# A change to a kernel

A Trainium2 kernel in raw Bass. Each change is traced through the code before it is run; then its result is given, and at the end why.

## The inputs

From the reference program:

~~~python
D_MODEL = 2048
BATCH = 1
SEQ = 2048
DEPTH = 1
CHUNK = 64
MEM_TOKENS = 256
MIX_WIDTH = D_MODEL
A_HEAD_DIM = 64
A_WIDTH = MIX_WIDTH // 2
A_HEADS = A_WIDTH // A_HEAD_DIM
A_KV_HEADS = max(1, A_HEADS // 8)
A_GROUP = A_HEADS // A_KV_HEADS
A_KV_WIDTH = A_KV_HEADS * A_HEAD_DIM
WINDOW = 128
WINDOW_CHUNKS = WINDOW // CHUNK
A_KEYS = WINDOW_CHUNKS * CHUNK
CONV_WIDTH = MIX_WIDTH // 4
CONV_TAPS = 3
MEM_HEADS = 4
MEM_WIDTH = MIX_WIDTH - A_WIDTH - CONV_WIDTH
MEM_HEAD_DIM = MEM_WIDTH // MEM_HEADS
N_BUCKETS = 32
MAX_DISTANCE = WINDOW
EPS = 1e-6
SPLIT_SIZES = (A_WIDTH, A_KV_WIDTH, A_KV_WIDTH, A_WIDTH,
               CONV_WIDTH, CONV_WIDTH, CONV_WIDTH, CONV_WIDTH,
               MEM_WIDTH, MEM_WIDTH)
IN_WIDTH = sum(SPLIT_SIZES)
kernel_name = "hymba_style_swa_sink_shortconv_memxattn_layer"
_drawn_inputs = setup_inputs
def setup_inputs(seed: int = 0) -> dict:
    key = jax.random.key(seed)
    ks = jax.random.split(key, 16)
    f32 = jnp.float32
    x = jax.random.normal(ks[0], (BATCH, SEQ, D_MODEL), f32)
    mem = jax.random.normal(ks[1], (BATCH, MEM_TOKENS, D_MODEL), f32)
    ln_gain = 1.0 + 0.02 * jax.random.normal(ks[2], (DEPTH, D_MODEL), f32)
    w_in = jax.random.normal(ks[3], (DEPTH, D_MODEL, IN_WIDTH), f32) * D_MODEL ** -0.5
    q_norm_a = 1.0 + 0.02 * jax.random.normal(ks[4], (DEPTH, A_HEAD_DIM), f32)
    k_norm_a = 1.0 + 0.02 * jax.random.normal(ks[5], (DEPTH, A_HEAD_DIM), f32)
    sinks = 0.5 * jax.random.normal(ks[6], (DEPTH, A_HEADS), f32)
    conv_w = jax.random.normal(ks[7], (DEPTH, CONV_TAPS, CONV_WIDTH), f32) * CONV_TAPS ** -0.5
    mem_ln_gain = 1.0 + 0.02 * jax.random.normal(ks[8], (DEPTH, D_MODEL), f32)
    w_mem_kv = jax.random.normal(ks[9], (DEPTH, D_MODEL, 2 * MEM_WIDTH), f32) * D_MODEL ** -0.5
    q_norm_m = 1.0 + 0.02 * jax.random.normal(ks[10], (DEPTH, MEM_HEAD_DIM), f32)
    k_norm_m = 1.0 + 0.02 * jax.random.normal(ks[11], (DEPTH, MEM_HEAD_DIM), f32)
    w_out = jax.random.normal(ks[12], (DEPTH, MIX_WIDTH, D_MODEL), f32) * MIX_WIDTH ** -0.5
    rel_bias = 0.5 * jax.random.normal(ks[13], (N_BUCKETS, A_HEADS), f32)
    return {"x": x, "mem": mem, "ln_gain": ln_gain, "w_in": w_in,
            "q_norm_a": q_norm_a, "k_norm_a": k_norm_a, "sinks": sinks, "conv_w": conv_w,
            "mem_ln_gain": mem_ln_gain, "w_mem_kv": w_mem_kv, "q_norm_m": q_norm_m,
            "k_norm_m": k_norm_m, "w_out": w_out, "rel_bias": rel_bias}
def setup_inputs(seed=0):
    import zlib
    import numpy as np
    out = dict(_drawn_inputs(seed))
    spreads = {}
    factors = {'ln_gain': 4.698,
     'q_norm_a': 57.51,
     'k_norm_a': 49.679,
     'sinks': 8.0,
     'mem_ln_gain': 41.3,
     'q_norm_m': 40.006,
     'k_norm_m': 40.375,
     'rel_bias': 8.0}
    for name, (base, spread) in spreads.items():
        noise = np.random.default_rng([zlib.crc32(name.encode()), seed]).standard_normal(out[name].shape)
        drawn = base * np.exp(spread * noise) if base else spread * noise
        out[name] = __import__('jax').numpy.asarray(drawn.astype(out[name].dtype))
    for name, factor in factors.items():
        out[name] = (out[name] * factor).astype(out[name].dtype)
    return out
~~~

## The kernel

This version passes the check below. Parts that the changes do not touch are left out, as marked.

~~~python
import math
from contextlib import ExitStack
import numpy as np
import concourse.bass as bass
from concourse import mybir
F32 = mybir.dt.float32
F32R = mybir.dt.float32r
ALU = mybir.AluOpType
ACT = mybir.ActivationFunctionType
AX = mybir.AxisListType
P = 128
D = 2048
SEQ = 2048
MEM = 256
A_HEAD, A_KV = 64, 2
CHUNK = 64
KEYS = 2 * CHUNK
M_HEADS, M_HEAD = 4, 128
EPS = 1e-6
BUCKETS, MAX_DISTANCE = 32, 128
MASKED = -1e30
TOK = 512
GROUPS = SEQ // TOK
KT = D // P
TT = TOK // P
CHUNKS = TOK // CHUNK
SLOT = 1024
KV_SLOTS, SB_SLOTS = 4, 8
Q_A, KV_A, G_A, B_C, C_C, X_C, G_C, Q_M, G_M = 0, 1024, 1280, 2304, 2816, 3328, 3840, 4352, 4864
TOKEN_BLOCKS = ("KV", "QM", "QA0", "QA1")
BLOCKS = ["KV", "QM", "QA0", "QA1", "C", "X", "B"]
COLUMN = {"KV": KV_A, "QM": Q_M, "QA0": Q_A, "QA1": Q_A + 512, "C": C_C, "X": X_C, "B": B_C}
GATES = [G_A, G_A + 512, G_C, G_M]
FLOW_SLOTS = KV_SLOTS + SB_SLOTS * 6
GATE_SLOT0 = FLOW_SLOTS
OUT_SLOT0 = GATE_SLOT0 + 4 * SB_SLOTS
GROUP_SLOTS = OUT_SLOT0 + 4 * SB_SLOTS
MEM_SLOTS = 2 * SB_SLOTS
USES = len(BLOCKS) + 8
MEM_USES = 2
MEM_DONE = 2
DONE = 3 * USES
UNITS = 24
FLOW0 = KV_SLOTS + SB_SLOTS
NORM_AT = {FLOW0 + 0: 0, FLOW0 + 8: 1, FLOW0 + 16: 2}
SCALE_AT = {s + 1: kind for s, kind in NORM_AT.items()}
Q_TURN_AT = {FLOW0 + 2: 0, FLOW0 + 11: 1, FLOW0 + 20: 2}
FIRST_AT = [s + 1 for s in Q_TURN_AT]
K_TURN_SLOT = 6
SCORES_AT = {FIRST_AT[u // 8] + u % 8: u for u in range(UNITS)}
TURN_AT = {s + 1: u for s, u in SCORES_AT.items()}
VALUES_AT = {s + 2: u for s, u in SCORES_AT.items()}
CONV_AT = {FLOW0 + SB_SLOTS * 4 + b: b for b in range(4)}
LAST_SLOT = {}
_s = 0
for _j, _b in enumerate(BLOCKS):
    _s += KV_SLOTS if _b == "KV" else SB_SLOTS
    LAST_SLOT[_s - 1] = (_j, _b)
REL = KEYS + CHUNK - 1
ROW = REL + 1
X_LOAD_S, X_SQ_S, RESID_S, X_TURN_S = 0, 2, 3, 4
def bucket_one_hot():
    rel = np.arange(REL) - (KEYS - 1)
    half, exact = BUCKETS // 2, BUCKETS // 4
# ... lines 65 to 70 left out
def program(nc, x, mem, ln_gain, w_in, q_norm_a, k_norm_a, sinks, conv_w, mem_ln_gain, w_mem_kv,
            q_norm_m, k_norm_m, w_out, rel_bias, one_hot, bias_rows, out):
    x, mem, out = x[0], mem[0], out[0]
    w_in, w_mem_kv, w_out = w_in[0], w_mem_kv[0], w_out[0]
    ctx = ExitStack()
    with ctx:
        def sb(name, shape, dt=F32):
            return ctx.enter_context(nc.sbuf_tensor(name, shape, dt))
        def bank(name, shape):
            return ctx.enter_context(nc.psum_tensor(name, shape, F32))
        def sem(name):
            return ctx.enter_context(nc.semaphore(name))
# ... lines 83 to 101 left out
        probs = sb("probs", [P, 2, 512])
        pt_at = -(-nc.sbuf_base // 32) * 32
        probs_t = sb("probs_t", [P, 4, P])
        pt_hi = nc.alloc_sbuf_tensor_at("pt_hi", [P, 512], F32R, offset=pt_at)
        pt_lo = sb("pt_lo", [P, 512], F32R)
        ident = sb("ident", [P, P])
        minus_half = sb("minus_half", [P, 32])
        gain = sb("gain", [P, KT])
        mem_gain = sb("mem_gain", [P, KT])
        taps = sb("taps", [P, 3, 4])
        carry = sb("carry", [P, 4, 2])
        edge = sb("edge", [P, 3, 4])
        norm_in = sb("norm_in", [P, 4])
        key_gain = sb("key_gain", [P, 2])
        sink = sb("sink", [P, 8])
        neg_sink = sb("neg_sink", [P, 8])
# ... lines 118 to 134 left out
        rel_tab = sb("rel_tab", [BUCKETS, 16])
        acc = [bank(f"acc{b}", [P, 512]) for b in range(4)]
        ps_s = bank("ps_s", [P, 512])
        ps_t = bank("ps_t", [P, 512])
        ps_o = bank("ps_o", [P, 512])
        ps_z = bank("ps_z", [P, 512])
        c_dma = sem("c_dma")
        c_pool = sem("c_pool")
        c_dve = sem("c_dve")
        bias_mm = sem("bias_mm")
        bias_sb = sem("bias_sb")
        bias_out = sem("bias_out")
# ... lines 147 to 162 left out
        x_free = sem("x_free")
# ... lines 164 to 207 left out
        def sums_stand(eng, done, b, slots):
            if b < 3:
                eng.wait_ge(dense_done, done + b + 1)
            else:
                eng.wait_ge(slot_used, slots)
        QCOLS = {0: 16, 1: 32, 2: 32}
        CONV_STEPS = 3 * 4 + 4
        PAIR_ORDER = (0, 2, 1, 3)
        def pair_bank(p):
            return ps_s if p < 2 else ps_z
        def query_bank(b):
            return ps_s if b % 2 == 0 else ps_z
        def a_queries(a):
            return early[:, 4 * a:4 * a + 4, :].rearrange("p b t -> p (b t)").rearrange(
                "p (h c q) -> p h c q", h=2, c=CHUNKS)
        def q_blocks(kind):
            return slice(12, 16) if kind == 0 else slice(4 * kind - 4, 4 * kind)
        def first_rows(tile):
            if tile < 2:
                return (xt if tile == 0 else stage[:, :, :].rearrange("p a b -> p (a b)"))[:, :] \
                    .rearrange("p (k c) -> p k c", c=P)
            half = (ungated, early)[(tile - 2) // 2]
            at = MEM + P * ((tile - 2) % 2)
            return half[:, :, at:at + P]
        @block.sync
        def _(sp):
            def weights(slot_mod, count, first, src):
                if not first:
                    sp.wait_ge(lo_ready, count - 3)
                sp.dma_start(raw[:, slot_mod, :].rearrange("p (j c) -> p j c", c=src.shape[1]),
                             src.rearrange("(j p) c -> p j c", p=P)).then_inc(raw_in[slot_mod], 16)
            for s in range(4):
                weights(s, s, True, w_mem_kv[256 * s:256 * s + 256, 0:512])
            for s in range(4, MEM_SLOTS):
                weights(s % 4, s, False, w_mem_kv[256 * (s % 8):256 * (s % 8) + 256,
                                                  512 * (s // 8):512 * (s // 8) + 512])
            sp.wait_ge(bias_sb, 1)
            sp.dma_start(bias_rows[:, :, 0:REL],
                         probs[0:16, 0, 0:REL].unsqueeze(1).broadcast_to([16, CHUNK, REL])
                         ).then_inc(bias_out, 16)
            sp.wait_ge(bias_out, 16)
            for half in range(2):
                for pair in range(8):
                    sp.dma_start(bias[64 * half:64 * half + 64, pair, :],
                                 bass.AP(bias_rows.tensor, (2 * pair + half) * CHUNK * ROW + CHUNK - 1,
                                         [[ROW - 1, CHUNK], [1, KEYS]])).then_inc(bias_in, 16)
            with sp.Fori(0, GROUPS) as g:
                base = g * GROUP_SLOTS + MEM_SLOTS
                at = 0
                for name in BLOCKS:
                    c0 = COLUMN[name]
                    if name == "KV":
                        for s in range(KV_SLOTS):
                            weights(s, base + s, False, w_in[512 * s:512 * s + 512, c0:c0 + 256])
                        at += KV_SLOTS
                    else:
                        for s in range(SB_SLOTS):
                            weights(s % 4, base + at + s, False,
                                    w_in[256 * s:256 * s + 256, c0:c0 + 512])
                        at += SB_SLOTS
                for c0 in GATES:
                    for s in range(SB_SLOTS):
                        weights(s % 4, base + at + s, False,
                                w_in[256 * s:256 * s + 256, c0:c0 + 512])
                    at += SB_SLOTS
                with sp.Fori(0, 4) as n:
                    for s in range(SB_SLOTS):
                        weights(s % 4, base + OUT_SLOT0 + n * SB_SLOTS + s, False,
                                w_out[256 * s:256 * s + 256, bass.ds(n * 512, 512)])
            end = MEM_SLOTS + GROUPS * GROUP_SLOTS
            for s in range(2):
                weights(s, end + s, False, w_out[256 * s:256 * s + 256, 0:512])
            sp.wait_ge(lo_ready, end + 2)
        @block.gpsimd
        def _(pool):
            nc.gpsimd.memset(ident[:, :], 0.0).then_inc(c_pool, 1)
            nc.gpsimd.memset(minus_half[:, :], -0.5).then_inc(c_pool, 1)
            pool.wait_ge(c_pool, 2)
            nc.gpsimd.affine_select(out=ident[:, :], in_=ident[:, :], compare_op=ALU.not_equal,
                                    fill=1.0, base=0, pattern=[[-1, P]],
                                    channel_multiplier=1).then_inc(c_pool, 1)
            pool.wait_ge(c_pool, 3)
            def low(slot_mod, count):
                pool.wait_ge(hi_ready, count + 1)
                nc.gpsimd.tensor_tensor(w_lo[:, slot_mod % 2, :], raw[:, slot_mod, :],
                                        w_hi[:, slot_mod % 2, :].bitcast(F32),
                                        ALU.subtract).then_inc(lo_ready, 1)
            def rsqrt(dst, src, n, mean, mean_count, done):
                pool.wait_ge(mean, mean_count)
                nc.gpsimd.tensor_tensor(dst, src, minus_half[:, 0:n], ALU.pow).then_inc(done, 1)
            def x_item(tile):
                rsqrt(x_scale[:, :], x_mean[:, 1:2], 1, x_meaned, tile + 1, x_rstd)
            low(0, 0)
            low(1, 1)
            x_item(0)
            x_item(1)
            for s in range(MEM_SLOTS):
                low((s + 2) % 4, s + 2)
                if s < TT:
                    x_item(2 + s)
                if s == SB_SLOTS:
                    rsqrt(k_scale[:, :], k_mean[:, :], 8, k_meaned, 1, k_rstd)
            with pool.Fori(0, GROUPS) as g:
                base = g * GROUP_SLOTS + MEM_SLOTS
                for s in range(FLOW_SLOTS):
                    low((s + 2) % 4, base + s + 2)
                    if s == KV_SLOTS:
                        rsqrt(k_scale[:, :], k_mean[:, :], 8, k_meaned, g + 2, k_rstd)
                    if s in NORM_AT:
                        kind = NORM_AT[s]
                        n = QCOLS[kind]
                        rsqrt(q_scale[:, 0:n], q_mean[:, 0:n], n, q_meaned, g * 3 + kind + 1, q_rstd)
                with pool.Fori(0, 4) as n:
                    for s in range(SB_SLOTS):
                        low((s + 2) % 4, base + GATE_SLOT0 + n * SB_SLOTS + s + 2)
                with pool.Fori(0, 4) as n:
                    for s in range(SB_SLOTS):
                        low((s + 2) % 4, base + OUT_SLOT0 + n * SB_SLOTS + s + 2)
                        if s == X_SQ_S:
                            x_item(g * TT + n + 2 + TT)
        @block.scalar
        def _(act):
            n_const = [0]
            def const(dst, src):
                act.dma_start(dst, src, allow_slow_non_contiguous=True).then_inc(c_dma, 16)
                n_const[0] += 1
            def rows_in(tile, src):
                act.dma_start(first_rows(tile), src.rearrange("p (k c) -> p k c", c=P)
                              ).then_inc(first_in[tile], 16)
            rows_in(0, mem[0:P, :])
            rows_in(1, mem[P:2 * P, :])
            const(probs_t[0:BUCKETS, :, :].rearrange("p a b -> p (a b)")[:, 0:REL], one_hot)
            const(rel_tab[:, :], rel_bias)
            const(gain[:, :], ln_gain[0].rearrange("(k p) -> p k", p=P))
            const(mem_gain[:, :], mem_ln_gain[0].rearrange("(k p) -> p k", p=P))
            for t in range(3):
                const(taps[:, t, :], conv_w[0, t].rearrange("(b p) -> p b", p=P))
            for half in range(2):
                rows = slice(64 * half, 64 * half + 64)
                const(norm_in[rows, 0:1], q_norm_a[0].unsqueeze(1))
                const(norm_in[rows, 1:2], k_norm_a[0].unsqueeze(1))
                const(sink[rows, :], bass.AP(sinks.tensor, half, [[0, 64], [2, 8]]))
            const(norm_in[:, 2:3], q_norm_m[0].unsqueeze(1))
            const(norm_in[:, 3:4], k_norm_m[0].unsqueeze(1))
            assert n_const[0] == N_CONST
            for s in (exped, probs_t_ready, o_ready):
                act.sem_inc(s, 1)
            for b in (2, 3):
                act.sem_inc(bank_free[b], MEM_USES)
            act.sem_inc(out_stored, 1)
            for tile in range(2, 2 + TT):
                rows_in(tile, x[P * (tile - 2):P * (tile - 1), :])
            act.wait_ge(bias_mm, 1)
            nc.scalar.activation(probs[0:16, 0, 0:REL], ps_z[0:16, 0:REL],
                                 ACT.Copy).then_inc(bias_sb, 1)
            act.wait_ge(bias_sb, 1)
            def high(slot_mod, count, early_slot=False):
                act.wait_ge(raw_in[slot_mod], (count - slot_mod) * 4 + 16)
                if not early_slot:
                    act.wait_ge(slot_used, count - 1)
                nc.scalar.activation(w_hi[:, slot_mod % 2, :], raw[:, slot_mod, :],
                                     ACT.Copy).then_inc(hi_ready, 1)
            def x_load(i, src):
                act.wait_ge(x_turned, i * 4 + 8 + 4 * TT)
                act.dma_start(xt[:, :], src).then_inc(x_in, 16)
            def x_square(tile, rows):
                if not isinstance(tile, int) or tile:
                    act.wait_ge(x_summed, tile)
                for q in range(4):
                    if not isinstance(tile, int) or tile or q:
                        act.wait_ge(x_squares, tile * 4 + q)
                    nc.scalar.activation(ps_z[:, :].rearrange("p (k c) -> p k c", c=P),
                                         rows[:, 4 * q:4 * q + 4, :], ACT.Square,
                                         accum_out=x_sq[:, q:q + 1]).then_inc(x_squares, 1)
            def first_high(k):
                act.wait_ge(x_turned, 8 + k + 1)
                nc.scalar.activation(h_hi[:, k, :], turn_bank(k)[:, :], ACT.Copy,
                                     scale=gain[:, k:k + 1]).then_inc(x_hi, 1)
            def x_high(tile, q, dst, gains, cols):
                act.wait_ge(x_turned, tile * 4 + q + 1)
                for j in range(4):
                    k = 4 * q + j
                    hi = nc.scalar.activation(dst[:, k, cols], turn_bank(q)[:, j * P:j * P + P],
                                              ACT.Copy, scale=gains[:, k:k + 1])
                hi.then_inc(x_hi, 1)
            def turn_bank(q):
                return ps_s if q % 2 == 0 else ps_t
# ... lines 395 to 423 left out
            def softmax_exp(g, u):
                U = g * UNITS + u
# ... lines 426 to 441 left out
            def probs_t_copy(g, u):
                U = g * UNITS + u
# ... lines 444 to 465 left out
            def attention_out(g, u):
                U = g * UNITS + u
# ... lines 468 to 479 left out
                            ungated[64 * h:64 * h + 64, 4 * a:4 * a + 4, CHUNK * c:CHUNK * c + CHUNK],
                            o[64:128, :, h, :], ACT.Copy)
                    cp.then_inc(o_low, 1)
            act.wait_ge(c_dma, 16 * N_CONST)
            high(0, 0, True)
            high(1, 1, True)
            for tile in range(2):
                act.wait_ge(first_in[tile], 16)
                x_square(tile, first_rows(tile))
                for q in range(4):
                    x_high(tile, q, mix_hi, mem_gain, slice(P * tile, P * tile + P))
            for s in range(MEM_SLOTS):
                if s == SB_SLOTS - 1:
                    for m in range(2):
                        act.wait_ge(slot_used, SB_SLOTS) if m else act.wait_ge(dense_done, 1)
                        nc.scalar.activation(stage[:, 2 + m, :], acc[m][:, :],
                                             ACT.Copy).then_inc(bank_free[m], 1)
                if s == MEM_SLOTS - 1:
                    for m in range(2):
                        act.wait_ge(slot_used, MEM_SLOTS) if m else act.wait_ge(dense_done, 2)
                        nc.scalar.activation(mem_v[:, m, :], acc[m][:, :],
                                             ACT.Copy).then_inc(bank_free[m], 1)
                high((s + 2) % 4, s + 2)
                if s < TT:
                    act.wait_ge(first_in[2 + s], 16)
                    x_square(2 + s, first_rows(2 + s))
                if s >= SB_SLOTS:
                    first_high(2 * s - 16)
                    first_high(2 * s - 15)
            with act.Fori(0, GROUPS) as g:
                base = g * GROUP_SLOTS + MEM_SLOTS
                for s in range(FLOW_SLOTS):
# ... lines 512 to 562 left out
        def _(dve):
            dve.sem_inc(mix_lo_ready, 1)
            nc.vector.memset(keys[:, :, :], 0.0).then_inc(c_dve, 1)
            nc.vector.memset(v_carry[:, :], 0.0).then_inc(c_dve, 1)
            nc.vector.memset(carry[:, :, :], 0.0).then_inc(c_dve, 1)
            nc.vector.memset(prev_mask[:, :], MASKED).then_inc(unmasked, 1)
            dve.wait_ge(c_dma, 16 * N_CONST)
            nc.vector.scalar_tensor_tensor(out=key_gain[:, 0:1], in0=norm_in[:, 0:1],
                                           scalar=A_HEAD ** -0.5, in1=norm_in[:, 1:2],
                                           op0=ALU.mult, op1=ALU.mult).then_inc(c_dve, 1)
            nc.vector.scalar_tensor_tensor(out=key_gain[:, 1:2], in0=norm_in[:, 2:3],
                                           scalar=M_HEAD ** -0.5, in1=norm_in[:, 3:4],
                                           op0=ALU.mult, op1=ALU.mult).then_inc(c_dve, 1)
            nc.vector.tensor_scalar(neg_sink[:, :], sink[:, :], -1.0, None,
                                    ALU.mult).then_inc(c_dve, 1)
            dve.wait_ge(c_dve, N_DVE)
            def turn_bank(q):
                return ps_s if q % 2 == 0 else ps_t
            def x_norm(tile, rows):
                dve.wait_ge(x_squares, tile * 4 + 4)
                nc.vector.tensor_reduce(x_mean[:, 0:1], x_sq[:, :], AX.X,
                                        ALU.add).then_inc(x_summed, 1)
                dve.wait_ge(x_summed, tile + 1)
                nc.vector.tensor_scalar(x_mean[:, 1:2], x_mean[:, 0:1], 1.0 / D, EPS,
                                        ALU.mult, ALU.add).then_inc(x_meaned, 1)
                dve.wait_ge(x_rstd, tile + 1)
                nc.vector.tensor_scalar(rows, rows, x_scale[:, 0:1], None,
                                        ALU.mult).then_inc(x_scaled, 1)
            def first_low(k):
                dve.wait_ge(x_hi, 8 + k + 1)
                nc.vector.scalar_tensor_tensor(
                    out=h_lo[:, k, :], in0=turn_bank(k)[:, :], scalar=gain[:, k:k + 1],
                    in1=h_hi[:, k, :].bitcast(F32), op0=ALU.mult,
                    op1=ALU.subtract).then_inc(x_free, 1)
            def x_low(tile, q, lo, hi, gains, cols):
                dve.wait_ge(x_hi, tile * 4 + q + 1)
                for j in range(4):
                    k = 4 * q + j
                    last = nc.vector.scalar_tensor_tensor(
                        out=lo[:, k, cols], in0=turn_bank(q)[:, j * P:j * P + P],
                        scalar=gains[:, k:k + 1], in1=hi[:, k, cols].bitcast(F32),
                        op0=ALU.mult, op1=ALU.subtract)
                last.then_inc(x_free, 1)
            def key_norm(rows, sq, heads, width, count, raw_wait):
                raw_wait()
                nc.vector.tensor_tensor(sq, rows, rows, ALU.mult).then_inc(k_squared, 1)
                dve.wait_ge(k_squared, count)
                nc.vector.tensor_reduce(k_sq[:, :], sq.rearrange("p (h d) -> p h d", d=width), AX.X,
                                        ALU.add).then_inc(k_summed, 1)
                dve.wait_ge(k_summed, count)
                nc.vector.tensor_scalar(k_mean[:, :], k_sq[:, :], 1.0 / width, EPS,
                                        ALU.mult, ALU.add).then_inc(k_meaned, 1)
                dve.wait_ge(k_rstd, count)
                r = rows.rearrange("p (h d) -> p h d", d=width)
                nc.vector.tensor_tensor(r, r, k_scale[:, :].unsqueeze(2).broadcast_to([P, heads, width]),
                                        ALU.mult).then_inc(k_normed, 1)
            def keys_in(g):
                dve.wait_ge(k_turned, g + 3)
                nc.vector.tensor_copy(keys[:, :, 0:CHUNK],
                                      keys[:, :, TOK:TOK + CHUNK]).then_inc(k_ready, 1)
                dve.wait_ge(k_ready, g * 2 + 1)
                for a in range(A_KV):
                    for half in range(2):
                        last = nc.vector.tensor_scalar(
                            keys[64 * half:64 * half + 64, a, CHUNK:],
                            ps_t[64 * a:64 * a + 64, :], key_gain[64 * a:64 * a + 64, 0:1], None,
                            ALU.mult)
                last.then_inc(k_ready, 1)
# ... lines 631 to 647 left out
            def query_norms(g, kind):
                for b in range(4):
                    dve.wait_ge(bank_free[b], g * USES + MEM_USES + kind + 2)
                n = QCOLS[kind]
                q = ungated[:, q_blocks(kind), :]
                sq = early[:, q_blocks(kind), :]
                nc.vector.tensor_tensor(sq, q, q, ALU.mult).then_inc(q_squared, 1)
                dve.wait_ge(q_squared, g * 3 + kind + 1)
                nc.vector.tensor_reduce(
                    q_sq[:, 0:n], sq.rearrange("p t (h d) -> p (t h) d", h=n // 4), AX.X,
                    ALU.add).then_inc(q_summed, 1)
                dve.wait_ge(q_summed, g * 3 + kind + 1)
                nc.vector.tensor_scalar(q_mean[:, 0:n], q_sq[:, 0:n], n / 4 / 512, EPS,
                                        ALU.mult, ALU.add).then_inc(q_meaned, 1)
            def scale_queries(g, kind):
                n = QCOLS[kind]
                dve.wait_ge(q_rstd, g * 3 + kind + 1)
                q = ungated[:, q_blocks(kind), :].rearrange("p t (h d) -> p (t h) d", h=n // 4)
                nc.vector.tensor_tensor(q, q, q_scale[:, 0:n].unsqueeze(2).broadcast_to(
                    [P, n, 2048 // n]), ALU.mult).then_inc(q_normed, 1)
            def probs_low(g, u):
                dve.wait_ge(pt_high, g * 16 + u - 7)
                nc.vector.tensor_tensor(pt_lo[:, :], ps_t[:, :], pt_hi[:, :].bitcast(F32),
                                        ALU.subtract).then_inc(probs_t_ready, 1)
            def attention_sum(g, u):
                dve.wait_ge(o_low, g * 16 + u - 7)
                a, c = (u - 8) // 8, u % 8
                hi = ps_o[0:64, :].rearrange("p (b h q) -> p b h q", b=4, h=2)
                for h in range(2):
                    o = ungated[64 * h:64 * h + 64, 4 * a:4 * a + 4, CHUNK * c:CHUNK * c + CHUNK]
                    last = nc.vector.tensor_tensor(o, hi[:, :, h, :], o, ALU.add)
                last.then_inc(o_ready, 1)
            def softmax(g, u):
                U = g * UNITS + u
                A = g * 16 + u - 8
# ... lines 683 to 728 left out
                def link(ins, n):
                    ins.then_inc(conv_step, 1)
                    dve.wait_ge(conv_step, done + n)
# ... lines 732 to 741 left out
                def link(ins, n):
                    ins.then_inc(conv_step, 1)
                    dve.wait_ge(conv_step, done + n)
# ... lines 745 to 752 left out
            def evacuate(j, name, g, slots):
# ... lines 754 to 763 left out
                elif name == "B":
                    for b in range(4):
                        sums_stand(dve, done, b, slots)
                        y = ungated[:, 8 + b, :]
                        nc.vector.tensor_tensor(y, acc[b][:, :], y, ALU.mult).then_inc(bank_free[b], 1)
            for tile in range(2):
                x_norm(tile, first_rows(tile))
                for q in range(4):
                    x_low(tile, q, mix_lo, mix_hi, mem_gain, slice(P * tile, P * tile + P))
            for tile in range(2, 2 + TT):
                x_norm(tile, first_rows(tile))
            def mem_raw():
                for m in range(2):
                    dve.wait_ge(bank_free[m], 1)
            key_norm(stage[:, 2:4, :].rearrange("p m c -> p (m c)"),
                     xt[:, 0:1024], 8, M_HEAD, 1, mem_raw)
            for k in range(12):
                first_low(k)
            for half in range(2):
                dve.wait_ge(k_turned, half + 1)
                nc.vector.tensor_scalar(mem_k[:, :, P * half:P * half + P],
                                        (ps_t if half == 0 else ps_o)[:, :].rearrange(
                                            "p (h k) -> p h k", h=4),
                                        key_gain[:, 1:2], None, ALU.mult).then_inc(mem_ready, 1)
            for k in range(12, KT):
                first_low(k)
            dve.wait_ge(bias_in, 16 * 16)
            with dve.Fori(0, GROUPS) as g:
                base = g * GROUP_SLOTS + MEM_SLOTS
                for s in range(FLOW_SLOTS):
# ... lines 794 to 796 left out
                        def kv_raw():
                            dve.wait_ge(v_hi, g * 4 + 4)
                        key_norm(stage[:, 2, :], stage[:, 3, :], 8, A_HEAD, g + 2, kv_raw)
                    if s == K_TURN_SLOT:
                        keys_in(g)
                    if s in SCALE_AT:
                        scale_queries(g, SCALE_AT[s])
                    if s in NORM_AT:
                        query_norms(g, NORM_AT[s])
                    if s in VALUES_AT and VALUES_AT[s] >= 8:
                        attention_sum(g, VALUES_AT[s])
                    if s in TURN_AT and TURN_AT[s] >= 8:
                        probs_low(g, TURN_AT[s])
                    if s in SCORES_AT:
                        softmax(g, SCORES_AT[s])
                    if s in CONV_AT:
                        if CONV_AT[s] == 0:
                            for b in range(4):
                                dve.wait_ge(bank_free[b], g * USES + MEM_USES + 6)
# ... lines 816 to 819 left out
                with dve.Fori(0, 4) as n:
                    for b in range(4):
                        G = g * 16 + n * 4 + b
# ... lines 823 to 833 left out
                    for b in range(4):
                        G = g * 16 + n * 4 + b
# ... lines 836 to 852 left out
        def _(pe):
            pe.sem_inc(turned, 2)
            pe.sem_inc(valued, 1)
            pe.wait_ge(c_dma, 16 * N_CONST)
            pe.wait_ge(c_pool, 3)
            pe.wait_ge(c_dve, N_DVE)
            nc.tensor.matmul(ps_z[0:16, 0:REL], rel_tab[:, :],
                             probs_t[0:BUCKETS, :, :].rearrange("p a b -> p (a b)")[:, 0:REL],
                             start=True, stop=True).then_inc(bias_mm, 1)
            def split_product(dst, st, mv, first, last):
                nc.tensor.matmul(dst, st[0], mv[0], start=first, stop=False)
                nc.tensor.matmul(dst, st[0], mv[1], start=False, stop=False)
                return nc.tensor.matmul(dst, st[1], mv[0], start=False, stop=last)
# ... lines 866 to 878 left out
            def token_slot(s, slots, par, count, uses, hi, lo, tiles):
                per = KT // slots
                width = SLOT // per
                pe.wait_ge(lo_ready, count + 1)
                for t in range(tiles):
                    if s == 0 and uses is not None:
                        pe.wait_ge(bank_free[t], uses)
                    for kk in range(per):
                        k, c = per * s + kk, width * kk
                        last = split_product(
                            acc[t][:, 0:width], (hi[:, k, P * t:P * t + P], lo[:, k, P * t:P * t + P]),
                            (w_hi[:, par, c:c + width], w_lo[:, par, c:c + width]),
                            k == 0, k == KT - 1)
                    if s == slots - 1 and t < tiles - 1:
                        last.then_inc(dense_done, 1)
                last.then_inc(slot_used, 1)
            def turn_bank(q):
                return ps_s if q % 2 == 0 else ps_t
            def x_turn(tile, q, rows, early_quad=False):
                pe.wait_ge(x_scaled, tile + 1)
                if not early_quad:
                    pe.wait_ge(x_free, tile * 4 + q - 1)
                for j in range(4):
                    last = nc.tensor.transpose(turn_bank(q)[:, j * P:j * P + P],
                                               rows[:, 4 * q + j, :], ident[:, :])
                last.then_inc(x_turned, 1)
            def first_turn(k):
                pe.wait_ge(x_scaled, 2 + TT)
                pe.wait_ge(x_free, 8 + k - 1)
                if k == 13:
                    pe.wait_ge(mem_ready, 1)
                for t in range(TT):
                    last = nc.tensor.transpose(turn_bank(k)[:, t * P:t * P + P],
                                               first_rows(2 + t)[:, k, :], ident[:, :])
                last.then_inc(x_turned, 1)
# ... lines 914 to 947 left out
            def turn_probs(g, u):
                U = g * UNITS + u
# ... lines 950 to 957 left out
            def values(g, u):
                U = g * UNITS + u
# ... lines 960 to 977 left out
            def turn_keys(g):
                pe.wait_ge(k_normed, g + 2)
                pe.wait_ge(probs_t_ready, g * UNITS + 1)
                pe.wait_ge(x_free, g * 16 + 24)
                for t in range(TT):
                    last = nc.tensor.transpose(ps_t[:, P * t:P * t + P],
                                               stage[:, 2, P * t:P * t + P], ident[:, :])
                last.then_inc(k_turned, 1)
            pe.wait_ge(bias_sb, 1)
            for tile in range(2):
                for q in range(4):
                    x_turn(tile, q, first_rows(tile), tile == 0 and q < 2)
            pe.wait_ge(x_free, 8)
            for s in range(MEM_SLOTS):
                token_slot(s % 8, SB_SLOTS, s % 2, s, 1 if s == 8 else None, mix_hi, mix_lo, 2)
                if s >= SB_SLOTS:
                    first_turn(2 * s - 16)
                    first_turn(2 * s - 15)
                if s == SB_SLOTS + 5:
                    pe.wait_ge(k_normed, 1)
                    pe.wait_ge(x_free, 8 + 12)
                    for half in range(2):
                        for h in range(M_HEADS):
                            last = nc.tensor.transpose(
                                (ps_t if half == 0 else ps_o)[:, P * h:P * h + P],
                                stage[:, 2 + half, P * h:P * h + P], ident[:, :])
                        last.then_inc(k_turned, 1)
            pe.wait_ge(mem_ready, 2)
            with pe.Fori(0, GROUPS) as g:
                base = g * GROUP_SLOTS + MEM_SLOTS
                at = 0
                for j, name in enumerate(BLOCKS):
                    uses = g * USES + MEM_USES + j
                    for s in range(KV_SLOTS if name == "KV" else SB_SLOTS):
                        if at == 0:
                            pe.wait_ge(x_free, g * 16 + 23)
                        if at == KV_SLOTS - 1:
                            pe.wait_ge(x_free, g * 16 + 24)
                        if name == "KV":
                            token_slot(s, KV_SLOTS, at % 2, base + at, uses, h_hi, h_lo, TT)
                        elif name in TOKEN_BLOCKS:
# ... lines 1019 to 1044 left out
                                   g * USES + n + MEM_USES + len(BLOCKS) + 4, mix_hi, mix_lo, TT)
                        if s >= X_TURN_S:
                            x_turn(tile, s - X_TURN_S, xt[:, :].rearrange("p (k c) -> p k c", c=P))
N_CONST = 15
N_DVE = 6
_INS = ["x", "mem", "ln_gain", "w_in", "q_norm_a", "k_norm_a", "sinks", "conv_w", "mem_ln_gain",
        "w_mem_kv", "q_norm_m", "k_norm_m", "w_out", "rel_bias"]
def kernel(**inputs):
    import concourse.bacc as bacc
    from concourse.bass_utils import run_bass_kernel_spmd
    nc = bacc.Bacc("TRN2", target_bir_lowering=False, num_devices=1)
    arrays, args = {}, []
    for name in _INS:
        a = np.ascontiguousarray(inputs[name])
        arrays[f"in_{name}"] = a
        args.append(nc.dram_tensor(f"in_{name}", a.shape, F32, kind="ExternalInput").ap())
    a = bucket_one_hot()
    arrays["one_hot"] = a
    args.append(nc.dram_tensor("one_hot", a.shape, F32, kind="ExternalInput").ap())
    args.append(nc.dram_tensor("bias_rows", (16, CHUNK, ROW), F32, kind="Internal").ap())
    args.append(nc.dram_tensor("out", (1, SEQ, D), F32, kind="ExternalOutput").ap())
    program(nc, *args)
    return run_bass_kernel_spmd(nc, [arrays], core_ids=[0]).results[0]["out"]
~~~

## The check

Each version is built for the chip and then run in the instruction-level simulator with its race detector on. The run must end, and the outputs must be finite and agree with the reference within bounds. A version can fail by a data race, a semaphore race, a deadlock, NaN or inf, wrong values, a read of memory that it has not written, or a refusal by the build. The simulator fills memory that was never written with NaN and refuses most reads of bytes that still belong to an earlier tile.

## Change 1, to the kernel above

~~~diff
--- before.py
+++ after.py
@@ -56,6 +56,10 @@
 for _j, _b in enumerate(BLOCKS):
     _s += KV_SLOTS if _b == "KV" else SB_SLOTS
     LAST_SLOT[_s - 1] = (_j, _b)
+FIRST_TURNS = [[] for _ in range(4)] + [[k] for k in range(8)] + [[8, 9], [10, 11], [12, 13], [14, 15]]
+K_TURN_MEM = 12
+BIAS_AT = 3
+MEM_GAIN, GAIN, TAPS, NORMS, VECS = 0, KT, 2 * KT, 2 * KT + 12, 2 * KT + 16
 REL = KEYS + CHUNK - 1
 ROW = REL + 1
 X_LOAD_S, X_SQ_S, RESID_S, X_TURN_S = 0, 2, 3, 4
@@ -106,12 +110,13 @@
         pt_lo = sb("pt_lo", [P, 512], F32R)
         ident = sb("ident", [P, P])
         minus_half = sb("minus_half", [P, 32])
-        gain = sb("gain", [P, KT])
-        mem_gain = sb("mem_gain", [P, KT])
-        taps = sb("taps", [P, 3, 4])
+        vec_rows = sb("vec_rows", [VECS, P])
+        vecs = sb("vecs", [P, VECS])
+        mem_gain, gain = vecs[:, MEM_GAIN:MEM_GAIN + KT], vecs[:, GAIN:GAIN + KT]
+        taps = vecs[:, TAPS:TAPS + 12].rearrange("p (t b) -> p t b", t=3)
+        norm_in = vecs[:, NORMS:NORMS + 4]
         carry = sb("carry", [P, 4, 2])
         edge = sb("edge", [P, 3, 4])
-        norm_in = sb("norm_in", [P, 4])
         key_gain = sb("key_gain", [P, 2])
         sink = sb("sink", [P, 8])
         neg_sink = sb("neg_sink", [P, 8])
@@ -138,6 +143,9 @@
         ps_t = bank("ps_t", [P, 512])
         ps_o = bank("ps_o", [P, 512])
         ps_z = bank("ps_z", [P, 512])
+        vecs_in = sem("vecs_in")
+        vecs_turned = sem("vecs_turned")
+        vecs_ready = sem("vecs_ready")
         c_dma = sem("c_dma")
         c_pool = sem("c_pool")
         c_dve = sem("c_dve")
@@ -236,15 +244,35 @@
                     sp.wait_ge(lo_ready, count - 3)
                 sp.dma_start(raw[:, slot_mod, :].rearrange("p (j c) -> p j c", c=src.shape[1]),
                              src.rearrange("(j p) c -> p j c", p=P)).then_inc(raw_in[slot_mod], 16)
-            for s in range(4):
+            def vec(row, n, src):
+                sp.dma_start(vec_rows[row:row + n, :], src).then_inc(vecs_in, 16)
+            weights(0, 0, True, w_mem_kv[0:256, 0:512])
+            vec(MEM_GAIN, KT, mem_ln_gain[0].rearrange("(k p) -> k p", p=P))
+            vec(GAIN, KT, ln_gain[0].rearrange("(k p) -> k p", p=P))
+            vec(TAPS, 12, conv_w[0].rearrange("t (b p) -> (t b) p", p=P))
+            for i, src in enumerate((q_norm_a, k_norm_a)):
+                for half in range(2):
+                    sp.dma_start(vec_rows[NORMS + i:NORMS + i + 1, 64 * half:64 * half + 64],
+                                 src).then_inc(vecs_in, 16)
+            vec(NORMS + 2, 1, q_norm_m)
+            vec(NORMS + 3, 1, k_norm_m)
+            for s in range(1, 4):
                 weights(s, s, True, w_mem_kv[256 * s:256 * s + 256, 0:512])
+            sp.dma_start(probs_t[0:BUCKETS, :, :].rearrange("p a b -> p (a b)")[:, 0:REL],
+                         one_hot).then_inc(c_dma, 16)
+            sp.dma_start(rel_tab[:, :], rel_bias).then_inc(c_dma, 16)
+            for half in range(2):
+                sp.dma_start(sink[64 * half:64 * half + 64, :],
+                             bass.AP(sinks.tensor, half, [[0, 64], [2, 8]]),
+                             allow_slow_non_contiguous=True).then_inc(c_dma, 16)
             for s in range(4, MEM_SLOTS):
                 weights(s % 4, s, False, w_mem_kv[256 * (s % 8):256 * (s % 8) + 256,
                                                   512 * (s // 8):512 * (s // 8) + 512])
-            sp.wait_ge(bias_sb, 1)
-            sp.dma_start(bias_rows[:, :, 0:REL],
-                         probs[0:16, 0, 0:REL].unsqueeze(1).broadcast_to([16, CHUNK, REL])
-                         ).then_inc(bias_out, 16)
+                if s == BIAS_AT + 5:
+                    sp.wait_ge(bias_sb, 1)
+                    sp.dma_start(bias_rows[:, :, 0:REL],
+                                 probs[0:16, 0, 0:REL].unsqueeze(1).broadcast_to([16, CHUNK, REL])
+                                 ).then_inc(bias_out, 16)
             sp.wait_ge(bias_out, 16)
             for half in range(2):
                 for pair in range(8):
@@ -298,9 +326,9 @@
             def x_item(tile):
                 rsqrt(x_scale[:, :], x_mean[:, 1:2], 1, x_meaned, tile + 1, x_rstd)
             low(0, 0)
-            low(1, 1)
             x_item(0)
             x_item(1)
+            low(1, 1)
             for s in range(MEM_SLOTS):
                 low((s + 2) % 4, s + 2)
                 if s < TT:
@@ -327,40 +355,18 @@
                             x_item(g * TT + n + 2 + TT)
         @block.scalar
         def _(act):
-            n_const = [0]
-            def const(dst, src):
-                act.dma_start(dst, src, allow_slow_non_contiguous=True).then_inc(c_dma, 16)
-                n_const[0] += 1
             def rows_in(tile, src):
                 act.dma_start(first_rows(tile), src.rearrange("p (k c) -> p k c", c=P)
                               ).then_inc(first_in[tile], 16)
-            rows_in(0, mem[0:P, :])
-            rows_in(1, mem[P:2 * P, :])
-            const(probs_t[0:BUCKETS, :, :].rearrange("p a b -> p (a b)")[:, 0:REL], one_hot)
-            const(rel_tab[:, :], rel_bias)
-            const(gain[:, :], ln_gain[0].rearrange("(k p) -> p k", p=P))
-            const(mem_gain[:, :], mem_ln_gain[0].rearrange("(k p) -> p k", p=P))
-            for t in range(3):
-                const(taps[:, t, :], conv_w[0, t].rearrange("(b p) -> p b", p=P))
-            for half in range(2):
-                rows = slice(64 * half, 64 * half + 64)
-                const(norm_in[rows, 0:1], q_norm_a[0].unsqueeze(1))
-                const(norm_in[rows, 1:2], k_norm_a[0].unsqueeze(1))
-                const(sink[rows, :], bass.AP(sinks.tensor, half, [[0, 64], [2, 8]]))
-            const(norm_in[:, 2:3], q_norm_m[0].unsqueeze(1))
-            const(norm_in[:, 3:4], k_norm_m[0].unsqueeze(1))
-            assert n_const[0] == N_CONST
+            for tile in range(2):
+                rows_in(tile, mem[P * tile:P * tile + P, :])
+            for tile in range(2, 2 + TT):
+                rows_in(tile, x[P * (tile - 2):P * (tile - 1), :])
             for s in (exped, probs_t_ready, o_ready):
                 act.sem_inc(s, 1)
             for b in (2, 3):
                 act.sem_inc(bank_free[b], MEM_USES)
             act.sem_inc(out_stored, 1)
-            for tile in range(2, 2 + TT):
-                rows_in(tile, x[P * (tile - 2):P * (tile - 1), :])
-            act.wait_ge(bias_mm, 1)
-            nc.scalar.activation(probs[0:16, 0, 0:REL], ps_z[0:16, 0:REL],
-                                 ACT.Copy).then_inc(bias_sb, 1)
-            act.wait_ge(bias_sb, 1)
             def high(slot_mod, count, early_slot=False):
                 act.wait_ge(raw_in[slot_mod], (count - slot_mod) * 4 + 16)
                 if not early_slot:
@@ -480,12 +486,14 @@
                             ungated[64 * h:64 * h + 64, 4 * a:4 * a + 4, CHUNK * c:CHUNK * c + CHUNK],
                             o[64:128, :, h, :], ACT.Copy)
                     cp.then_inc(o_low, 1)
-            act.wait_ge(c_dma, 16 * N_CONST)
-            high(0, 0, True)
-            high(1, 1, True)
             for tile in range(2):
                 act.wait_ge(first_in[tile], 16)
                 x_square(tile, first_rows(tile))
+                high(tile, tile, True)
+                if tile == 0:
+                    act.wait_ge(vecs_turned, 1)
+                    nc.scalar.activation(vecs[:, :], ps_o[:, 0:VECS], ACT.Copy).then_inc(vecs_ready, 1)
+                    act.wait_ge(vecs_ready, 1)
                 for q in range(4):
                     x_high(tile, q, mix_hi, mem_gain, slice(P * tile, P * tile + P))
             for s in range(MEM_SLOTS):
@@ -503,9 +511,12 @@
                 if s < TT:
                     act.wait_ge(first_in[2 + s], 16)
                     x_square(2 + s, first_rows(2 + s))
-                if s >= SB_SLOTS:
-                    first_high(2 * s - 16)
-                    first_high(2 * s - 15)
+                if s == BIAS_AT:
+                    act.wait_ge(bias_mm, 1)
+                    nc.scalar.activation(probs[0:16, 0, 0:REL], ps_o[0:16, 0:REL],
+                                         ACT.Copy).then_inc(bias_sb, 1)
+                for k in FIRST_TURNS[s]:
+                    first_high(k)
             with act.Fori(0, GROUPS) as g:
                 base = g * GROUP_SLOTS + MEM_SLOTS
                 for s in range(FLOW_SLOTS):
@@ -566,16 +577,7 @@
             nc.vector.memset(v_carry[:, :], 0.0).then_inc(c_dve, 1)
             nc.vector.memset(carry[:, :, :], 0.0).then_inc(c_dve, 1)
             nc.vector.memset(prev_mask[:, :], MASKED).then_inc(unmasked, 1)
-            dve.wait_ge(c_dma, 16 * N_CONST)
-            nc.vector.scalar_tensor_tensor(out=key_gain[:, 0:1], in0=norm_in[:, 0:1],
-                                           scalar=A_HEAD ** -0.5, in1=norm_in[:, 1:2],
-                                           op0=ALU.mult, op1=ALU.mult).then_inc(c_dve, 1)
-            nc.vector.scalar_tensor_tensor(out=key_gain[:, 1:2], in0=norm_in[:, 2:3],
-                                           scalar=M_HEAD ** -0.5, in1=norm_in[:, 3:4],
-                                           op0=ALU.mult, op1=ALU.mult).then_inc(c_dve, 1)
-            nc.vector.tensor_scalar(neg_sink[:, :], sink[:, :], -1.0, None,
-                                    ALU.mult).then_inc(c_dve, 1)
-            dve.wait_ge(c_dve, N_DVE)
+            dve.wait_ge(c_dve, 3)
             def turn_bank(q):
                 return ps_s if q % 2 == 0 else ps_t
             def x_norm(tile, rows):
@@ -768,6 +770,13 @@
                         nc.vector.tensor_tensor(y, acc[b][:, :], y, ALU.mult).then_inc(bank_free[b], 1)
             for tile in range(2):
                 x_norm(tile, first_rows(tile))
+                if tile == 0:
+                    dve.wait_ge(vecs_ready, 1)
+                    for i, width in enumerate((A_HEAD, M_HEAD)):
+                        nc.vector.scalar_tensor_tensor(
+                            out=key_gain[:, i:i + 1], in0=norm_in[:, 2 * i:2 * i + 1],
+                            scalar=width ** -0.5, in1=norm_in[:, 2 * i + 1:2 * i + 2],
+                            op0=ALU.mult, op1=ALU.mult).then_inc(c_dve, 1)
                 for q in range(4):
                     x_low(tile, q, mix_lo, mix_hi, mem_gain, slice(P * tile, P * tile + P))
             for tile in range(2, 2 + TT):
@@ -775,9 +784,16 @@
             def mem_raw():
                 for m in range(2):
                     dve.wait_ge(bank_free[m], 1)
+            dve.wait_ge(c_dma, 64)
+            nc.vector.tensor_scalar(neg_sink[:, :], sink[:, :], -1.0, None,
+                                    ALU.mult).then_inc(c_dve, 1)
+            dve.wait_ge(c_dve, 6)
+            before_keys = FIRST_TURNS[SB_SLOTS - 1][-1] + 1
+            for k in range(before_keys):
+                first_low(k)
             key_norm(stage[:, 2:4, :].rearrange("p m c -> p (m c)"),
                      xt[:, 0:1024], 8, M_HEAD, 1, mem_raw)
-            for k in range(12):
+            for k in range(before_keys, FIRST_TURNS[K_TURN_MEM][-1] + 1):
                 first_low(k)
             for half in range(2):
                 dve.wait_ge(k_turned, half + 1)
@@ -785,7 +801,7 @@
                                         (ps_t if half == 0 else ps_o)[:, :].rearrange(
                                             "p (h k) -> p h k", h=4),
                                         key_gain[:, 1:2], None, ALU.mult).then_inc(mem_ready, 1)
-            for k in range(12, KT):
+            for k in range(FIRST_TURNS[K_TURN_MEM][-1] + 1, KT):
                 first_low(k)
             dve.wait_ge(bias_in, 16 * 16)
             with dve.Fori(0, GROUPS) as g:
@@ -799,16 +815,16 @@
                         key_norm(stage[:, 2, :], stage[:, 3, :], 8, A_HEAD, g + 2, kv_raw)
                     if s == K_TURN_SLOT:
                         keys_in(g)
-                    if s in SCALE_AT:
-                        scale_queries(g, SCALE_AT[s])
-                    if s in NORM_AT:
-                        query_norms(g, NORM_AT[s])
                     if s in VALUES_AT and VALUES_AT[s] >= 8:
                         attention_sum(g, VALUES_AT[s])
                     if s in TURN_AT and TURN_AT[s] >= 8:
                         probs_low(g, TURN_AT[s])
                     if s in SCORES_AT:
                         softmax(g, SCORES_AT[s])
+                    if s in SCALE_AT:
+                        scale_queries(g, SCALE_AT[s])
+                    if s in NORM_AT:
+                        query_norms(g, NORM_AT[s])
                     if s in CONV_AT:
                         if CONV_AT[s] == 0:
                             for b in range(4):
@@ -853,12 +869,10 @@
         def _(pe):
             pe.sem_inc(turned, 2)
             pe.sem_inc(valued, 1)
-            pe.wait_ge(c_dma, 16 * N_CONST)
             pe.wait_ge(c_pool, 3)
-            pe.wait_ge(c_dve, N_DVE)
-            nc.tensor.matmul(ps_z[0:16, 0:REL], rel_tab[:, :],
-                             probs_t[0:BUCKETS, :, :].rearrange("p a b -> p (a b)")[:, 0:REL],
-                             start=True, stop=True).then_inc(bias_mm, 1)
+            pe.wait_ge(vecs_in, 16 * 9)
+            nc.tensor.transpose(ps_o[:, 0:VECS], vec_rows[:, :], ident[0:VECS, 0:VECS]
+                                ).then_inc(vecs_turned, 1)
             def split_product(dst, st, mv, first, last):
                 nc.tensor.matmul(dst, st[0], mv[0], start=first, stop=False)
                 nc.tensor.matmul(dst, st[0], mv[1], start=False, stop=False)
@@ -905,7 +919,7 @@
             def first_turn(k):
                 pe.wait_ge(x_scaled, 2 + TT)
                 pe.wait_ge(x_free, 8 + k - 1)
-                if k == 13:
+                if k == FIRST_TURNS[K_TURN_MEM][-1] + 2:
                     pe.wait_ge(mem_ready, 1)
                 for t in range(TT):
                     last = nc.tensor.transpose(turn_bank(k)[:, t * P:t * P + P],
@@ -983,19 +997,24 @@
                     last = nc.tensor.transpose(ps_t[:, P * t:P * t + P],
                                                stage[:, 2, P * t:P * t + P], ident[:, :])
                 last.then_inc(k_turned, 1)
-            pe.wait_ge(bias_sb, 1)
             for tile in range(2):
                 for q in range(4):
                     x_turn(tile, q, first_rows(tile), tile == 0 and q < 2)
             pe.wait_ge(x_free, 8)
             for s in range(MEM_SLOTS):
                 token_slot(s % 8, SB_SLOTS, s % 2, s, 1 if s == 8 else None, mix_hi, mix_lo, 2)
-                if s >= SB_SLOTS:
-                    first_turn(2 * s - 16)
-                    first_turn(2 * s - 15)
-                if s == SB_SLOTS + 5:
+                if s == BIAS_AT:
+                    pe.wait_ge(c_dma, 64)
+                    pe.wait_ge(vecs_ready, 1)
+                    nc.tensor.matmul(ps_o[0:16, 0:REL], rel_tab[:, :],
+                                     probs_t[0:BUCKETS, :, :].rearrange("p a b -> p (a b)")[:, 0:REL],
+                                     start=True, stop=True).then_inc(bias_mm, 1)
+                for k in FIRST_TURNS[s]:
+                    first_turn(k)
+                if s == K_TURN_MEM:
                     pe.wait_ge(k_normed, 1)
-                    pe.wait_ge(x_free, 8 + 12)
+                    pe.wait_ge(x_free, 8 + FIRST_TURNS[s][-1] + 1)
+                    pe.wait_ge(bias_sb, 1)
                     for half in range(2):
                         for h in range(M_HEADS):
                             last = nc.tensor.transpose(
@@ -1009,10 +1028,8 @@
                 for j, name in enumerate(BLOCKS):
                     uses = g * USES + MEM_USES + j
                     for s in range(KV_SLOTS if name == "KV" else SB_SLOTS):
-                        if at == 0:
-                            pe.wait_ge(x_free, g * 16 + 23)
-                        if at == KV_SLOTS - 1:
-                            pe.wait_ge(x_free, g * 16 + 24)
+                        if at < KV_SLOTS:
+                            pe.wait_ge(x_free, g * 16 + 21 + at)
                         if name == "KV":
                             token_slot(s, KV_SLOTS, at % 2, base + at, uses, h_hi, h_lo, TT)
                         elif name in TOKEN_BLOCKS:
@@ -1045,8 +1062,6 @@
                                    g * USES + n + MEM_USES + len(BLOCKS) + 4, mix_hi, mix_lo, TT)
                         if s >= X_TURN_S:
                             x_turn(tile, s - X_TURN_S, xt[:, :].rearrange("p (k c) -> p k c", c=P))
-N_CONST = 15
-N_DVE = 6
 _INS = ["x", "mem", "ln_gain", "w_in", "q_norm_a", "k_norm_a", "sinks", "conv_w", "mem_ln_gain",
         "w_mem_kv", "q_norm_m", "k_norm_m", "w_out", "rel_bias"]
 def kernel(**inputs):
~~~

### Trace

1. The diff, in order.
 - Constants: `FIRST_TURNS`, `K_TURN_MEM = 12`, `BIAS_AT = 3`, `VECS = 48`.
 - SBUF: `vec_rows` [48,128] and `vecs` [128,48] replace `gain`, `mem_gain`, `taps`, `norm_in`. Three semaphores are new.
 - SP: loads nine vector pieces and four `c_dma` pieces. The bias row store moves to s = 8.
 - Pool: `low(1, 1)` moves behind two `x_item` calls.
 - ACT: const loads and the whole `c_dma` wait go. `high` moves behind `x_square`, `vecs` is copied from `ps_o`, and the bias copy moves to s = 3. `first_high` follows `FIRST_TURNS`.
 - DVE: `key_gain` and `neg_sink` move. `first_low` is split at 4 and 10. Query norm and scale move behind softmax.
 - PE: vector transpose into `ps_o`, bias matmul at s = 3 into `ps_o`, first turns from s = 4. The `x_free` waits in KV become 21, 22, 23, 24 plus 16g.

2. Are all rows of `vec_rows` written? Rows 0..15 are mem gain, 16..31 gain, 32..43 taps, 44 and 45 the two A norms in two 64-column halves each, 46 and 47 the M norms. DMAs: 1+1+1+4+2 = 9, and `pe.wait_ge(vecs_in, 16 * 9)` waits for the full total, so no partial count can stand in. The taps rearrangement gives row t*4+b, which the view `p (t b) -> p t b` reads back. `norm_in` columns 0,1 and 2,3 match `2 * i` and `2 * i + 1`.

3. Is the transpose legal? The input has 48 partitions and 128 columns, the identity is [48,48], and the output [128,48] fp32 takes 192 bytes of one PSUM bank. `ident` stands by `c_pool` 3. ACT reads after `vecs_turned`, writes all of `vecs`, and waits `vecs_ready` before `x_high`. DVE waits `vecs_ready` before `key_gain` and `x_low`. Every printed reader of the gains is later than one of those.

4. `c_dma`: one_hot, rel_bias and two sink halves give 4 × 16 = 64. PE waits 64 before the bias matmul and DVE waits 64 before `neg_sink`. ACT no longer waits itself; the hidden softmax work on ACT comes after DVE signals given behind its wait. `c_dve` runs 3, then 4 and 5 for `key_gain`, then 6. `dve.wait_ge(c_dve, 6)` comes before `keys_in` and `mem_k` read `key_gain`. The dropped PE wait on `c_dve` protected memsets; DVE passes `wait_ge(c_dve, 3)` before any `x_free`, which PE waits on.

5. Start-up as a possible cycle. ACT: square 0, `high(0)`, vecs copy, then `x_high(0)` needs `x_turned`. That needs `x_scaled` 1, then `x_rstd` 1 from Pool, which sits behind `low(0,0)` with `hi_ready` 1 already given. `x_item(1)` needs DVE `x_norm(1)`, which needs ACT `x_square(1)`; ACT issues that before `high(1)`. Pool's `low(1,1)` follows. No cycle.

6. `ps_o` ownership: vec transpose, ACT read (`vecs_ready`), bias matmul behind `pe.wait_ge(vecs_ready, 1)`, ACT read (`bias_sb`), key transposes behind `pe.wait_ge(bias_sb, 1)`. Each change of engine has a wait. `ps_z` is now left to ACT's squares alone at this stage, so PE's removed early wait on `bias_sb` protects nothing there.

7. Bias and SP. At s = 3 ACT does `high` for count 5, square 5, then waits `bias_mm`. PE gives that after slot 3. SP waits `bias_sb` after issuing weights 8, which need only `lo_ready` 5. Raw 5 is therefore issued long before the wait. Reads of `bias_rows` remain behind `bias_out`, and DVE's `bias_in` wait still precedes the group loop, so `probs` is not overwritten under the DMA.

8. First turns. `FIRST_TURNS[4..11]` hold k = 0..7, then pairs up to 15. At s = 4 PE waits `x_scaled` 6; square 5 came at ACT s = 3, and `x_item(5)` follows Pool's `low` of count 5, which needs `slot_used` 4. All given. k = 2 at s = 6 waits `x_free` 9, the first `first_low`. DVE reaches that after `x_norm(5)` and `c_dma`, without needing keys.

9. Does `key_norm` block the turns? `before_keys` = 4. `first_low(3)` needs `first_high(3)` at ACT s = 7, issued after the evacuations, which need `slot_used` 8. PE's turn 3 needs `x_free` 10, the low of k = 1. Then `key_norm` needs `k_rstd`: Pool s = 8 follows `low` of count 10, needing `slot_used` 9. PE slot 8 needs `bank_free` 1 and `lo_ready` 9, available. PE's turn 5 (s = 9) needs `x_free` 12, already due; turn 6 needs 13, after `key_norm`. It runs on.

10. Key transposes at s = 12: `FIRST_TURNS[12]` = [8, 9], so PE waits `x_free` 18, the low of k = 9, and DVE's second range runs 4..9. That agrees. `ps_t` is then free. Turn 11 is the next odd user of `ps_t`, and `9 + 2` = 11 carries the `mem_ready` 1 wait; turn 10 uses `ps_s`. DVE does the `mem_k` halves, then lows 10..15. The total of `x_free` is 24 as before.

11. Are the weaker group waits enough? For g = 0, at = 0 reads k 0..3 and 21 means lows through k = 12; at = 3 waits 24, all 16. For g = 1 the last tile's four quads bring `x_free` to 37, 38, 39, 40; at = 0 needs quad 0 of every tile, which is 37, and so on to 40. Each low waited for its `x_hi`, so `h_hi` is covered too.

12. DVE order in the flow: norms at s = 12, 20, 28, scales at 13, 21, 29, scores at 15..22, 24..31, 33..40. At s = 20 DVE now does softmax 5 first. Pool sits in `rsqrt` after `low` has raised `lo_ready` to base+23, so PE can pass slot 20 and give scores. At s = 28 the same margin holds for sum 10, low 11, softmax 12. Turns of queries at 23 and 32 lie behind the scales. Norm 1 touches blocks 0..3 and norm 2 blocks 4..7; `attention_sum` first writes those at 26 and 35. Bodies of `softmax`, `softmax_exp`, `scores` and `values` are left out, so their inner waits are not judged.

13. Space: `vec_rows` adds 512 bytes and `vecs` 192, against about 192 removed. The total cannot be formed, as allocations are left out. Earlier writes to `h_hi` at s = 4 meet no printed alias.

14. Weighing: no printed line leaves an access unordered or a wait unmet. The riskiest new access is the shared use of `ps_o`, closed by the `vecs_ready` and `bias_sb` waits on PE; next is the relaxed `x_free` wait, closed by the quad count. Residual risk lies in hidden bodies and SBUF space. The forecast is a pass.

Verdict before the run: it passes the check (chance of passing: 84 in 100).

### Result

The version passed the check.

## Why change 1 passed

A near version deadlocked:

~~~text
DeadlockException: Deadlock detected!
simulate(): machine quiescent with 57 timeline(s) still parked — deadlock:
  core 0 I-2406: parked on SemWait { wait: SyncWait { sync_type: semaphore, id: 133, ant_name: Some("x_rstd"), wait_mode: sem_ge_imm, wait_value: Some(1), wait_reg: None }, receive_overhead_ns: 7 }
  core 0 I-3514: parked on SemWait { wait: SyncWait { sync_type: semaphore, id: 132, ant_name: Some("x_scaled"), wait_mode: sem_ge_imm, wait_value: Some(1), wait_reg: None }, receive_overhead_ns: 29 }
[cut]
~~~

From that version to this one (the hunks that bear on the fault; one other is left out):

~~~diff
--- before.py
+++ after.py
@@ -59,4 +59,5 @@
 FIRST_TURNS = [[] for _ in range(4)] + [[k] for k in range(8)] + [[8, 9], [10, 11], [12, 13], [14, 15]]
 K_TURN_MEM = 12
+BIAS_AT = 3
 MEM_GAIN, GAIN, TAPS, NORMS, VECS = 0, KT, 2 * KT, 2 * KT + 12, 2 * KT + 16
 REL = KEYS + CHUNK - 1
@@ -268,8 +269,9 @@
                 weights(s % 4, s, False, w_mem_kv[256 * (s % 8):256 * (s % 8) + 256,
                                                   512 * (s // 8):512 * (s // 8) + 512])
-            sp.wait_ge(bias_sb, 1)
-            sp.dma_start(bias_rows[:, :, 0:REL],
-                         probs[0:16, 0, 0:REL].unsqueeze(1).broadcast_to([16, CHUNK, REL])
-                         ).then_inc(bias_out, 16)
+                if s == BIAS_AT + 5:
+                    sp.wait_ge(bias_sb, 1)
+                    sp.dma_start(bias_rows[:, :, 0:REL],
+                                 probs[0:16, 0, 0:REL].unsqueeze(1).broadcast_to([16, CHUNK, REL])
+                                 ).then_inc(bias_out, 16)
             sp.wait_ge(bias_out, 16)
             for half in range(2):
@@ -325,7 +327,7 @@
                 rsqrt(x_scale[:, :], x_mean[:, 1:2], 1, x_meaned, tile + 1, x_rstd)
             low(0, 0)
-            low(1, 1)
             x_item(0)
             x_item(1)
+            low(1, 1)
             for s in range(MEM_SLOTS):
                 low((s + 2) % 4, s + 2)
@@ -510,9 +512,10 @@
                     act.wait_ge(first_in[2 + s], 16)
                     x_square(2 + s, first_rows(2 + s))
+                if s == BIAS_AT:
+                    act.wait_ge(bias_mm, 1)
+                    nc.scalar.activation(probs[0:16, 0, 0:REL], ps_o[0:16, 0:REL],
+                                         ACT.Copy).then_inc(bias_sb, 1)
                 for k in FIRST_TURNS[s]:
                     first_high(k)
-            act.wait_ge(bias_mm, 1)
-            nc.scalar.activation(probs[0:16, 0, 0:REL], ps_z[0:16, 0:REL],
-                                 ACT.Copy).then_inc(bias_sb, 1)
             with act.Fori(0, GROUPS) as g:
                 base = g * GROUP_SLOTS + MEM_SLOTS
@@ -786,7 +789,10 @@
                                     ALU.mult).then_inc(c_dve, 1)
             dve.wait_ge(c_dve, 6)
+            before_keys = FIRST_TURNS[SB_SLOTS - 1][-1] + 1
+            for k in range(before_keys):
+                first_low(k)
             key_norm(stage[:, 2:4, :].rearrange("p m c -> p (m c)"),
                      xt[:, 0:1024], 8, M_HEAD, 1, mem_raw)
-            for k in range(FIRST_TURNS[K_TURN_MEM][-1] + 1):
+            for k in range(before_keys, FIRST_TURNS[K_TURN_MEM][-1] + 1):
                 first_low(k)
             for half in range(2):
@@ -998,4 +1004,10 @@
             for s in range(MEM_SLOTS):
                 token_slot(s % 8, SB_SLOTS, s % 2, s, 1 if s == 8 else None, mix_hi, mix_lo, 2)
+                if s == BIAS_AT:
+                    pe.wait_ge(c_dma, 64)
+                    pe.wait_ge(vecs_ready, 1)
+                    nc.tensor.matmul(ps_o[0:16, 0:REL], rel_tab[:, :],
+                                     probs_t[0:BUCKETS, :, :].rearrange("p a b -> p (a b)")[:, 0:REL],
+                                     start=True, stop=True).then_inc(bias_mm, 1)
                 for k in FIRST_TURNS[s]:
                     first_turn(k)
@@ -1011,8 +1023,4 @@
                         last.then_inc(k_turned, 1)
             pe.wait_ge(mem_ready, 2)
-            pe.wait_ge(c_dma, 64)
-            nc.tensor.matmul(ps_z[0:16, 0:REL], rel_tab[:, :],
-                             probs_t[0:BUCKETS, :, :].rearrange("p a b -> p (a b)")[:, 0:REL],
-                             start=True, stop=True).then_inc(bias_mm, 1)
             with pe.Fori(0, GROUPS) as g:
                 base = g * GROUP_SLOTS + MEM_SLOTS
~~~

The easiest place to break is start-up. ACT now issues `high(1)` only after tile 0's `x_high`, which waits `x_turned`, so PE's `x_scaled` 1, so DVE's `x_rstd` 1. Pool must give that from `x_item(0)`. Here both `x_item` calls stand before `low(1, 1)`, whose `hi_ready` 2 comes from that late `high(1)`.

The near version kept `low(1, 1)` first: Pool waited for ACT and ACT, through PE and DVE, for Pool. The message fits, with `x_rstd` parked at 1 and `x_scaled` at 1. In the kernel before the change, `high(0)` and `high(1)` both preceded the squares.

Two later cycles, masked there and not run, are also closed. `first_turn(2)` waits `x_free` 9 from `first_low(0)`. The near version put that behind `key_norm`, which waits `bank_free` from ACT's s = 7, after `first_high(2)`; lows 0 to 3 now come first. ACT's `high` of count 16 needs a load that SP issued after its `bias_sb` wait, while ACT gave `bias_sb` only after that loop. The bias copy now sits at s = 3 and SP waits after weights 8.

The deciding rule comes from the code: an engine's program stops at its own wait, so increments behind it cannot meet a wait they depend on.

On a chip. No chip run of this version is shown, and a pass in the simulator leaves that open.

The trace in hindsight. The forecast was right. Step 5 decided it: it walked `low(0,0)`, both `x_item` calls and `low(1,1)` against `high(1)` and found no cycle. Step 9 closed the `key_norm` order with `x_free` 12 before and 13 after, and step 7 the bias wait of SP. Steps 12 and 13 rested partly on left-out bodies and allocations; the pass settles the space doubt and, for the simulator's run only, the inner waits.

To carry over. When producer calls are moved behind a cross-engine wait on one engine, walk every other in-order engine that consumes them and check that nothing queued behind that consumer is needed to release the wait.
